# Transformer blocks with latent, differential and sparse attention plus gated feed-forward layers

A Trainium2 kernel in Tile, and a series of changes to it. Each change is traced through the code, then its result is given.

The kernel keeps the activations as eight [128, 512] tiles and streams the blocks that `weight` loads through the tags "raw", "hi" and "lo", so that `mm3` forms each of their products from three float32r matmuls of high and low parts. In Mixer1, `inputs` builds the latent-attention operands and the shared tables; `run` then steps through 28 attention units, scoring unit n, transposing unit n-1 and multiplying unit n-2 by its values, while PLAN names the generators whose pieces fill the gaps. TensorE multiplies and transposes into four PSUM tags of two tiles each; ScalarE and VectorE evacuate and split, GpSimd takes SBUF-only additions and multiplications, and DRAM scratch tiles move data across partitions. Tile derives all semaphores from the accesses, so what the author has to get right is the program order and the number of slots of each tag. A tile holds its slot from its first write until its last access.

## The inputs

The reference program's inputs, by name, type and shape:

~~~text
x: float32 [1, 512, 1024]
ffn_norm_g: float32 [2, 2, 1024]
ffn_w_gate: float32 [2, 2, 1024, 2816]
ffn_w_up: float32 [2, 2, 1024, 2816]
ffn_w_down: float32 [2, 2, 2816, 1024]
mix_norm_g: float32 [2, 1024]
w_in: float32 [2, 1024, 2488]
mla_q_norm_g: float32 [2, 256]
mla_w_uq: float32 [2, 256, 384]
mla_kv_norm_g: float32 [2, 128]
mla_w_ukv: float32 [2, 128, 512]
diff_lambda: float32 [2, 4, 32]
diff_norm_g: float32 [2, 64]
nsa_cmp_pos: float32 [2, 2, 32, 64]
nsa_cmp_w1: float32 [2, 2, 2048, 256]
nsa_cmp_b1: float32 [2, 2, 256]
nsa_cmp_w2: float32 [2, 2, 256, 64]
nsa_gate_b: float32 [2, 24]
w_out: float32 [2, 1024, 1024]
final_norm_g: float32 [1024]
c_2: float32 [1, 1024]
ctx_2: float32 [1, 256, 1024]
c_ctx_2: float32 [1024]
ada_w_2: float32 [1, 1024, 9216]
ada_b_2: float32 [1, 9216]
norm1_w_2: float32 [1, 1024]
ffn1_w1_2: float32 [1, 1024, 2816]
ffn1_w3_2: float32 [1, 1024, 2816]
ffn1_w2_2: float32 [1, 2816, 1024]
norm2_w_2: float32 [1, 1024]
w_in_2: float32 [1, 1024, 3616]
ret_decay_f_2: float32 [1, 4]
ret_decay_b_2: float32 [1, 4]
ret_norm_w_2: float32 [1, 512]
gla_gate_w_f_2: float32 [1, 16, 256]
gla_gate_b_f_2: float32 [1, 256]
gla_gate_w_b_2: float32 [1, 16, 256]
gla_gate_b_b_2: float32 [1, 256]
gla_norm_w_2: float32 [1, 512]
w_out_2: float32 [1, 1024, 1024]
norm3_w_2: float32 [1, 1024]
ffn2_w1_2: float32 [1, 1024, 2816]
ffn2_w3_2: float32 [1, 1024, 2816]
ffn2_w2_2: float32 [1, 2816, 1024]
final_norm_w_2: float32 [1024]
~~~

## The kernel

This version passes the check below. Parts that the changes do not touch are left out, as marked.

~~~python
import math
from contextlib import ExitStack
import numpy as np
import concourse.bass as bass
import concourse.tile as tile
from concourse import mybir
F32 = mybir.dt.float32
F32R = mybir.dt.float32r
I32 = mybir.dt.int32
AF = mybir.ActivationFunctionType
ALU = mybir.AluOpType
AX = mybir.AxisListType
P = 128
T = 512
D = 1024
KB = D // P
DFF = 2816
NF = DFF // P
CHUNKS = ((0, 8), (8, 16), (16, 22))
EPS = 1e-6
NEG = -1e30
TC = 256
# ... lines 23 to 27 left out
def _col(v):
    return np.ascontiguousarray(np.asarray(v).reshape(-1, P).T)
# ... lines 30 to 34 left out
def _first_cols():
    ar = np.arange
    dq, dk, dv, nq, nkv, ng = 416, 672, 928, 1184, 1696, 2464
    def kv(t, c, g):
        return nkv + ((t * 2 + c) * 2 + g) * 64
# ... lines 40 to 52 left out
    da = np.concatenate([32 * m + ar(16) for m in range(8)])
    blocks = [k3, vc, k1, k2, a0, a0 + 32, a1, a1 + 32, ckv, cq[:128], cq[128:],
              dq + da, dq + da + 16, dk + da, dk + da + 16]
    tok = np.concatenate([dv + ar(256), kv(1, 1, 0) + ar(64), kv(1, 1, 1) + ar(64),
# ... lines 57 to 59 left out
    def __init__(self):
        self.cols, self.off, self.n = [], {}, 0
# ... lines 62 to 68 left out
def layout(inp):
# ... lines 70 to 86 left out
    uq = f["mla_w_uq"].reshape(2, 256, 4, 96)
    ro = np.arange(32)
    uqc = np.concatenate([uq[..., :64].reshape(2, 256, 256), uq[..., 64:].reshape(2, 256, 128),
                          uq[..., 64 + np.roll(ro, 16)].reshape(2, 256, 128)], axis=2)
    a["uq"] = np.ascontiguousarray(uqc.reshape(2, 2, P, 512).transpose(0, 2, 1, 3))
    ukv = f["mla_w_ukv"].reshape(2, 128, 4, 128)
# ... lines 93 to 103 left out
    for l in range(2):
        vec.add(f"qn{l}", _col(f["mla_q_norm_g"][l]))
        vec.add(f"kvn{l}", _col(f["mla_kv_norm_g"][l]))
        vec.add(f"dn{l}", np.tile(f["diff_norm_g"][l], 2)[:, None])
# ... lines 108 to 143 left out
def layout_second(f, a, vec):
# ... lines 145 to 151 left out
    a["win2_tok"] = np.ascontiguousarray(
        np.stack([w[:, t].reshape(4, 2, P, 512).transpose(0, 2, 1, 3) for t in tok]))
    for n, k in (("g1", "ffn1_w1_2"), ("u1", "ffn1_w3_2"), ("d1", "ffn1_w2_2"),
                 ("g2", "ffn2_w1_2"), ("u2", "ffn2_w3_2"), ("d2", "ffn2_w2_2")):
        a[n] = _blk(f[k][0])
# ... lines 157 to 193 left out
class Net:
    COMMON = {"act": (1024, 10), "f": (1024, 8), "x": (512, 8), "r1": (512, 2), "r2": (512, 2),
              "sm": (512, 2), "oo": (512, 2), "acc": (512, 1), "sq": (512, 2), "rb": (512, 1),
              "raw": (512, 4), "hi": (512, 4), "lo": (512, 4)}
    FIRST = {"m": (1024, 4), "ro": (1024, 1), "hl": (1024, 2), "pt0": (768, 1), "pt1": (768, 1),
             "pt2": (1024, 1), "p": (1280, 4)}
    SECOND = {"g": (1024, 11), "h2": (512, 8)}
    PSUM = {"s": 2, "t": 2, "o": 2, "j": 2}
    def __init__(self, ctx, tc, d, off, out):
        self.tc, self.nc, self.d, self.off, self.out = tc, tc.nc, d, off, out
        ent = ctx.enter_context
        self.const = ent(tc.tile_pool(name="const", bufs=1))
        self.ap = ent(tc.tile_pool(name="ap", bufs=1))
        self.ps = ent(tc.tile_pool(name="ps", bufs=1, space=bass.MemoryType.PSUM))
        self.dp = ent(tc.tile_pool(name="dp", bufs=1, space=bass.MemoryType.DRAM))
# ... lines 209 to 212 left out
    def stage(self, tags):
        self.mix.close()
        self.tags = tags
        self.mp = self.mix.enter_context(self.tc.tile_pool(name=self.nm("mix"), bufs=1))
# ... lines 217 to 219 left out
    def psum(self, tag):
        return self.ps.tile([P, T], F32, tag=tag, name=self.nm(tag), bufs=self.PSUM[tag])
    def g(self, tag, *shape, dt=F32):
        pool = self.ap if tag in self.COMMON else self.mp
        words, bufs = self.COMMON.get(tag) or self.tags[tag]
        assert int(np.prod(shape[1:])) <= words
        return pool.tile(list(shape), dt, tag=tag, name=self.nm(tag), bufs=bufs)
    def small(self, tag, *shape, dt=F32, bufs=2):
        return self.ap.tile(list(shape), dt, tag=tag, name=self.nm(tag), bufs=bufs)
    def dram(self, *shape):
        return self.dp.tile(list(shape), F32, name=self.nm("dram"))
    def vcol(self, name, i):
        o, n = self.off[name]
        assert i < n
        return self.vec[:, o + i:o + i + 1]
    def vcols(self, name):
        o, n = self.off[name]
        return self.vec[:, o:o + n]
    def setup(self):
        nc, d = self.nc, self.d
        self.x = [self.g("x", P, T) for i in range(KB)]
        self.vec = self.const.tile([P, d["vec"].shape[1]], F32, name="vec")
# ... lines 242 to 244 left out
        self.one = self.const.tile([P, P], F32, name="one")
        nc.vector.memset(self.one, 1.0)
        self.eps = self.const.tile([P, 1], F32, name="eps")
        nc.vector.memset(self.eps, EPS)
    def setup_first(self):
        nc, d = self.nc, self.d
        for k in ("ident", "half", "cmask", "cneg"):
            t = self.const.tile(list(d[k].shape), F32, name=k)
            nc.sync.dma_start(t, d[k])
            setattr(self, k, t)
    def weight(self, src, shape):
        nc = self.nc
        a, b = shape
        step = max(1, 512 // b)
        hs, ls = [], []
        for i in range(0, a, step):
            n = min(step, a - i)
            raw = self.g("raw", P, n, b)
            hi = self.g("hi", P, n, b, dt=F32R)
            lo = self.g("lo", P, n, b, dt=F32R)
            nc.sync.dma_start(raw, src[:, i:i + n, :])
            nc.scalar.copy(hi, raw)
            self.lo[0].tensor_tensor(lo, raw, hi.bitcast(F32), op=ALU.subtract)
            self.lo = self.lo[1:] + self.lo[:1]
            hs += [hi[:, k, :] for k in range(n)]
            ls += [lo[:, k, :] for k in range(n)]
        return hs, ls
    def mm3(self, ps, sh, sl, mh, ml, first=True, last=True):
        mm = self.nc.tensor.matmul
        mm(ps, sh, mh, start=first, stop=False)
        mm(ps, sh, ml, start=False, stop=False)
        mm(ps, sl, mh, start=False, stop=last)
    def mmk(self, ps, w, act, cols=slice(None), part=None):
        nk = len(w[0])
        for k in range(*(part or (0, nk))):
            a = act[k]
            self.mm3(ps, w[0][k][:, cols], w[1][k][:, cols], a[:, 0, :], a[:, 1, :], k == 0, k == nk - 1)
    def split(self, dst_hi, dst_lo, src):
        self.nc.scalar.copy(dst_hi, src)
        self.nc.vector.tensor_sub(dst_lo, src, dst_hi.bitcast(F32))
    def split_scaled(self, dst_hi, dst_lo, src, g):
        self.nc.scalar.activation(dst_hi, src, AF.Copy, scale=g)
        self.nc.vector.scalar_tensor_tensor(dst_lo, src, g, dst_hi.bitcast(F32),
                                            op0=ALU.mult, op1=ALU.subtract)
    def col_sums(self, sums, ones, tag="j", w=T):
        n = ones.shape[-1]
        pc = self.psum(tag)
        for i in range(w // P):
            for k, m in enumerate(sums):
                self.nc.tensor.matmul(pc[:, n * i:n * (i + 1)], m[:, P * i:P * (i + 1)], ones,
                                      start=k == 0, stop=k == len(sums) - 1)
        return pc[:, 0:n * (w // P)]
    def rsqrt_col(self, src, n):
        nc = self.nc
        r = self.small("rc", P, src.shape[-1], bufs=6)
        nc.scalar.activation(r, src, AF.Sqrt, bias=self.eps, scale=1.0 / n)
        nc.vector.reciprocal(r, r)
        return r
    def spread(self, r, out, tag="j", parts=1):
        w = r.shape[-1] // parts * P
        m = P // parts
        ps = self.psum(tag)[:, 0:w]
        for i in range(w // P):
            for k in range(parts):
                c = parts * i + k
                self.nc.tensor.matmul(ps[m * k:m * (k + 1), P * i:P * (i + 1)],
                                      r[:, c:c + 1].to_broadcast((P, m)), self.ident, start=True, stop=True)
        rb = self.g(out, P, T)[:, 0:w]
        self.nc.scalar.copy(rb, ps)
        return rb
    def rsqrt(self, sums, n, out, w=T, tag="j"):
        return self.spread(self.rsqrt_col(self.col_sums(sums, self.one[:, 0:1], tag, w), n), out, tag)
    def sq_acc(self, st, src, first, key="acc"):
# ... lines 318 to 321 left out
        else:
            sq = self.g("sq", P, T)
            nc.scalar.activation(sq, src, AF.Square)
            nc.gpsimd.tensor_tensor(st[key], st[key], sq, op=ALU.add)
    def prep(self, o, gname, st):
        if o == 0:
# ... lines 328 to 338 left out
    def ffn(self, wg, wu, wd, streams):
        nc = self.nc
        def gated(s, pg, pu, fl):
            n = s["n"]
            sg = self.g("r2", P, n)
            if s["rb"] is not None:
                gt = self.g("r1", P, n)
                nc.vector.tensor_mul(gt, pg, s["rb"])
                nc.scalar.activation(sg, gt, AF.Silu)
            else:
                nc.scalar.activation(sg, pg, AF.Silu)
# ... lines 350 to 352 left out
            self.split(ff[:, 0, :], ff[:, 1, :], av)
            fl.append(ff)
        wait = []
        for c, (f0, f1) in enumerate(CHUNKS):
            fs = [[] for s in streams]
            for f in range(f0, f1):
                g = self.weight(wg[f], (KB, P))
                u = self.weight(wu[f], (KB, P))
                for s, fl in zip(streams, fs):
                    pg, pu = s["pgu"]()
                    late = s.get("late")
                    if late and f == 0:
# ... lines 365 to 367 left out
                        late[0]()
                        wait = [late[1], lambda s=s, pg=pg, pu=pu, fl=fl: gated(s, pg, pu, fl)]
                        continue
                    self.mmk(pg, g, s["act"])
# ... lines 372 to 374 left out
                    self.mmk(pu, u, s["act"])
                    gated(s, pg, pu, fl)
                self.hook()
            for o in range(KB):
                w = self.weight(wd[o][:, f0:f1, :], (f1 - f0, P))
                if c == 0 and o < 2:
                    self.hook()
                for s, fl in zip(streams, fs):
                    po = s["pd"]()
                    self.mmk(po, w, fl)
                    s["upd"](o, po, c == len(CHUNKS) - 1)
    def ffn_first(self, idx, st, after):
        nc = self.nc
        s = {}
        def upd(o, po, last):
            t = self.g("sq", P, T)
            nc.vector.scalar_tensor_tensor(t, po, 0.5, s["rb"], op0=ALU.mult, op1=ALU.mult)
            if last:
# ... lines 393 to 398 left out
        def spread():
            s["rb"] = self.spread(s["rc"], "rb")
# ... lines 401 to 405 left out
            self.nc.sync.dma_start(self.out[i], self.x[i])
class Mixer1:
    OFF = (0, 128, 384, 768)
    GROUPS = ((2, 3), (1,), (0,))
    def __init__(self, net, l, st, after):
        self.z, self.l, self.st, self.after = net, l, st, after
        self.nc, self.d = net.nc, net.d
        self.lam_init = 0.8 - 0.6 * math.exp(-0.3 * l)
    def run(self):
        z, nc, d = self.z, self.nc, self.d
        z.lo = [nc.gpsimd, nc.vector]
        self.t32 = z.g("m", P, 2, T)
        nc.sync.dma_start(self.t32, d["tab32"])
        self.xs = z.dram(KB, P, T)
        for o in range(KB):
            nc.sync.dma_start(self.xs[o], z.x[o])
        self.o_mla, self.o_diff, self.o_nsa = [None] * 2, [None] * 2, [None] * 4
        self.vst = [None] * 4
        self.dd, self.dq = [None] * 2, [None] * 2
        self.sp = [{}, {}]
        self.late = []
        self.inputs()
        units = self.mla() + self.diff() + self.nsa(0) + self.nsa(1)
        gens = dict(k=self.sparse_keys(), c0=self.compress(0), c1=self.compress(1), x=self.load())
        for b in range(4):
            gens[f"v{b}"] = self.values(b)
        for g in range(2):
            gens[f"q{g}"] = self.sparse_queries(g)
            gens[f"n{g}"] = self.nsa_cmp(g)
            gens[f"d{g}"] = self.diff_block(g)
        for o in range(KB):
            gens[f"a{o}"] = self.out(0, o)
        for p in range(2):
            for pr in range(4):
                gens["bc"[p] + f"o{pr}"] = self.out(1 + p, pr)
        for n in range(len(units) + 2):
            get = lambda i: units[i] if 0 <= i < len(units) else None
            slots = (self.PLAN.get(n, "") + "|||").split("|")[:4]
            self.step(get(n), get(n - 1), get(n - 2), get(n + 1),
                      [[gens[f] for f in s.split()] for s in slots])
        for pr in range(4):
            next(gens[f"co{pr}"], None)
        for g in gens.values():
            assert next(g, None) is None
        z.lo = [nc.vector]
    PLAN = {0: "v0|||k", 1: "k|k v0|k|v1", 2: "q0|v1||q0", 3: "q0|q0||c0",
            4: "c0|c0|c0|c0 v2", 5: "c0|v2|c0", 6: "c0||c1|c0", 7: "c1|c1|c1|v3", 8: "c1|v3|c1", 9: "c1|||q1",
            10: "c1|||q1", 11: "q1|q1", 12: "n0|n0|n0|x d0", 13: "|||n0", 14: "|||d1 a0", 15: "|||a1",
            16: "|||a2", 17: "|||a3", 18: "|||a4", 19: "|||", 20: "n1|n1|n1|", 21: "n1|||a5", 22: "", 23: "|||a6",
            24: "|||bo0", 25: "|||", 26: "|||bo1", 27: "|||a7", 28: "bo2|||", 29: "bo3|||"}
    def step(self, m, t, v, nxt, fill):
        z = self.z
        def fills(k):
            for g in fill[k]:
                next(g)
        if nxt is not None and nxt.get("load"):
            nxt["load"]()
        if m is not None:
            m["p"], m["sc"] = z.g("p", P, 1280), z.small("sc", P, 12, bufs=6)
            self.score(m, 3)
            self.score(m, 2)
            self.recip(m, 2)
        if v is not None and v.get("value"):
            v["value"](v)
        fills(0)
        for k, i in ((0, 1), (1, 0), (2, None)):
            if t is not None and t.get("value"):
                self.transpose_p(t, k)
            if m is not None and i is not None:
                self.score(m, i)
                if i == 0:
                    self.recip(m, 0)
            fills(k + 1)
        late, self.late = self.late, []
        for f in late:
            f()
    def proj(self, b, tag="j"):
        z = self.z
        w = z.weight(self.d["win"][self.l, b], (KB, P))
        ps = z.psum(tag)
        z.mmk(ps, w, self.st["act"])
        return ps
    def keep(self, src, rows=P):
        z, nc = self.z, self.nc
        hl = z.g("hl", rows, 2, T, dt=F32R)
        z.split(hl[:, 0, :], hl[:, 1, :], src)
        t = z.dram(2, rows, T)
        nc.sync.dma_start(t.rearrange("s p t -> p s t"), hl.bitcast(F32))
        return t
    def rope_pair(self, pa, pb, c, s, scale=None):
        z, nc = self.z, self.nc
        o = z.g("ro", P, 2, T)
        t1, t2 = z.g("r1", P, T), z.g("r2", P, T)
        nc.vector.tensor_mul(t1, pa, c)
        nc.vector.tensor_mul(t2, pb, s)
        nc.gpsimd.tensor_tensor(o[:, 0, :], t1, t2, op=ALU.subtract)
        yield
        t3, t4 = z.g("r1", P, T), z.g("r2", P, T)
        nc.vector.tensor_mul(t3, pb, c)
        nc.vector.tensor_mul(t4, pa, s)
        nc.gpsimd.tensor_tensor(o[:, 1, :], t3, t4, op=ALU.add)
        if scale is not None:
            nc.gpsimd.tensor_tensor(o, o, scale.unsqueeze(1).to_broadcast((P, 2, T)), op=ALU.mult)
        yield
        t = z.dram(4, P, T)
        hl = [z.g("hl", P, 2, T, dt=F32R) for _ in range(2)]
        z.split(hl[0], hl[1], o)
        for k in range(2):
            nc.sync.dma_start(t[2 * k:2 * k + 2].rearrange("s p t -> p s t"), hl[k].bitcast(F32))
        return t
    @staticmethod
    def now(gen):
        while True:
            try:
                next(gen)
            except StopIteration as e:
                return e.value
    def sigmoid(self, dst, src):
        nc = self.nc
        nc.scalar.activation(dst, src, AF.Exp, scale=-1.0)
        nc.vector.tensor_scalar(dst, dst, 1.0, None, op0=ALU.add)
        nc.vector.reciprocal(dst, dst)
    def values(self, b):
        z, nc = self.z, self.nc
        ps = self.proj(15 + b)
        t = z.g("x", P, T)
        nc.vector.tensor_mul(t, ps, self.rb)
        yield
        pt = z.psum("j")
        for i in range(4):
            nc.tensor.transpose(pt[:, P * i:P * (i + 1)], t[:, P * i:P * (i + 1)], z.ident)
        self.vst[b] = v = z.g("f", P, 4, 2, P, dt=F32R)
        z.split(v[:, :, :, 0:64], v[:, :, :, 64:128], pt.rearrange("p (i e d) -> p i e d", i=4, e=2))
        yield
    def load(self):
        z, nc = self.z, self.nc
        z.x = [z.g("x", P, T) for o in range(KB)]
        for o in range(KB):
            nc.sync.dma_start(z.x[o], self.xs[o])
        yield
# ... lines 546 to 595 left out
        c = 0
        for j in self.GROUPS[k]:
            pt[j] = (t, c)
            c += T - P * j
    def pv(self, po, pt, v, first, last):
        for j in range(4):
            t, c = pt[j]
            n = T - P * j
            for k in range(2):
                self.nc.tensor.matmul(po[:, P * j:], v(j), t[:, k, c:c + n],
                                      start=first and j == 0 and k == 0, stop=last and j == 3 and k == 1)
    def fold(self, dst, po, rows):
        nc = self.nc
        t = self.z.g("r1", 64, T)
        nc.scalar.copy(t, po[64:128])
        nc.vector.tensor_add(dst[rows], po[0:64], t)
    def out_block(self, src):
        z = self.z
        a = z.g("act", P, 2, T, dt=F32R)
        z.split(a[:, 0, :], a[:, 1, :], src)
        return a
    def inputs(self):
        z, nc, d, l = self.z, self.nc, self.d, self.l
        act = self.st["act"]
        c32, s32 = self.t32[:, 0, :], self.t32[:, 1, :]
        w8 = z.weight(d["win"][l, 8], (KB, P))
        w9 = z.weight(d["win"][l, 9], (KB, P))
        p8, p9 = z.psum("j"), z.psum("j")
        z.mmk(p8, w8, act, part=(0, KB - 1))
        z.mmk(p9, w9, act, part=(0, KB - 1))
        z.mmk(p8, w8, act, part=(KB - 1, KB))
        z.mmk(p9, w9, act, part=(KB - 1, KB))
        rc = z.rsqrt_col(z.col_sums([self.st["acc"]], z.one[:, 0:1], "o"), D)
        p10 = self.proj(10, "t")
        rb = self.rb = z.spread(rc, "rb", "o")
        ck = z.g("r1", P, T)
        nc.vector.tensor_mul(ck, p8, rb)
        sqk = z.g("sq", P, T)
        nc.scalar.activation(sqk, ck, AF.Square)
        def scaled(src, g):
            a = z.g("f", P, 2, T, dt=F32R)
            z.split_scaled(a[:, 0, :], a[:, 1, :], src, g)
            return a
        ak = scaled(ck, z.vcol(f"kvn{l}", 0))
        cq, sqs = [], []
        def query(ps, b):
            c = z.g("r2", P, T)
            nc.vector.tensor_mul(c, ps, rb)
            s = z.g("x", P, T)
            nc.scalar.activation(s, c, AF.Square)
            cq.append(scaled(c, z.vcol(f"qn{l}", b)))
            sqs.append(s)
        query(p9, 0)
        query(p10, 1)
        w = z.weight(d["win_misc"][l], (KB, 88))
        ps = z.psum("t")
        rkc = z.rsqrt_col(z.col_sums([sqk], z.one[:, 0:1], "s"), 128)
        z.mmk(ps[0:88], w, act)
        rk = z.spread(rkc, "x", "s")
        k0, k1 = z.g("r1", 32, T), z.g("r2", 32, T)
        nc.vector.tensor_mul(k0, ps[0:32], c32[0:32])
        nc.vector.scalar_tensor_tensor(k1, ps[32:64], z.vcol("sign16", 0)[0:32], s32[0:32],
                                       op0=ALU.mult, op1=ALU.mult)
        nc.gpsimd.tensor_tensor(k0, k0, k1, op=ALU.add)
        nc.gpsimd.tensor_tensor(k0, k0, rb[0:32], op=ALU.mult)
        self.kr = self.keep(k0, 32)
        gt = z.g("r1", 24, T)
        nc.vector.tensor_mul(gt, ps[64:88], rb[0:24])
        wk = z.weight(d["ukv"][l].unsqueeze(1), (1, 512))
        self.kn, self.qn = [], []
        for b in range(2):
            ps = z.psum("j")
            z.mmk(ps, wk, [ak], cols=slice(P * b, P * (b + 1)))
            t = z.g("r1", P, T)
            nc.vector.tensor_mul(t, ps, rk)
            self.kn.append(self.keep(t))
        self.vm = [z.g("x", P, 4, P, dt=F32R) for _ in range(4)]
        for i in range(4):
            ps = z.psum("o")[:, 0:256]
            q = slice(P * i, P * (i + 1))
            z.mm3(ps, ak[:, 0, q], ak[:, 1, q], wk[0][0][:, 256:512], wk[1][0][:, 256:512])
            z.split_scaled(self.vm[i][:, :, 0:64], self.vm[i][:, :, 64:128],
                           ps.rearrange("p (h d) -> p h d", h=4), rkc[:, i:i + 1])
        rqc = z.rsqrt_col(z.col_sums(sqs, z.one[:, 0:1], "s"), 256)
        pa = self.proj(11, "t")
        rq = z.spread(rqc, "x", "s")
        wq = z.weight(d["uq"][l], (2, 512))
        for b in range(2):
            ps = z.psum("j")
            z.mmk(ps, wq, cq, cols=slice(P * b, P * (b + 1)))
            t = z.g("r1", P, T)
            nc.vector.tensor_mul(t, ps, rq)
            self.qn.append(self.keep(t))
        p1, p2 = z.psum("j"), z.psum("j")
        z.mmk(p1, wq, cq, cols=slice(256, 384))
        z.mmk(p2, wq, cq, cols=slice(384, 512))
        t1, t2 = z.g("r1", P, T), z.g("r2", P, T)
        nc.vector.tensor_mul(t1, p1, c32)
        nc.vector.scalar_tensor_tensor(t2, p2, z.vcol("sign16", 0), s32, op0=ALU.mult, op1=ALU.mult)
        nc.gpsimd.tensor_tensor(t1, t1, t2, op=ALU.add)
        nc.gpsimd.tensor_tensor(t1, t1, rq, op=ALU.mult)
        self.qr = self.keep(t1)
        pb = self.proj(12, "t")
        self.dd[0] = self.now(self.rope_pair(pa, pb, c32, s32, rb))
        pg = z.psum("s")
        for i in range(4):
            nc.tensor.transpose(pg[:, 24 * i:24 * i + 24], gt[:, P * i:P * (i + 1)], z.ident[0:24, 0:24])
        gb = z.small("gb", P, 24, bufs=1)
        nc.sync.dma_start(gb, d["gate_b"][l].partition_broadcast(P))
        self.gate = z.small("gate", P, 4, 24, bufs=1)
        nc.vector.tensor_tensor(self.gate, pg[:, 0:96].rearrange("p (i g) -> p i g", i=4),
                                gb.unsqueeze(1).to_broadcast((P, 4, 24)), op=ALU.add)
        self.sigmoid(self.gate, self.gate)
        self.diff_consts()
        self.nsa_tables()
        pa = self.proj(13, "t")
        pb = self.proj(14, "t")
        self.dd[1] = self.now(self.rope_pair(pa, pb, c32, s32, rb))
    def mla(self):
        z, nc = self.z, self.nc
        f = lambda v: v.bitcast(F32)
        units = []
        st = {}
        for h in range(4):
            hp, e = h // 2, h % 2
            def load(h=h, hp=hp, e=e):
                q = z.g("f", P, 2, T, dt=F32R)
                k = z.g("f", P, 2, T, dt=F32R)
                src = lambda t, a, b: t[:, a:b, :].rearrange("s p t -> p s t")
                nc.sync.dma_start(f(q[0:64]), src(self.qn[hp], 64 * e, 64 * e + 64))
                nc.sync.dma_start(f(q[64:96]), src(self.qr, 32 * h, 32 * h + 32))
                nc.sync.dma_start(f(k[0:64]), src(self.kn[hp], 64 * e, 64 * e + 64))
                nc.sync.dma_start(f(k[64:96]), src(self.kr, 0, 32))
                st[h] = q, k
            def mm(ps, i, w, h=h):
                q, k = st[h]
                z.mm3(ps, q[0:96, 0, P * i:P * (i + 1)], q[0:96, 1, P * i:P * (i + 1)],
                      k[0:96, 0, 0:w], k[0:96, 1, 0:w])
            def value(u, h=h, hp=hp, e=e):
                if e == 0:
                    st["o", hp] = z.g("oo", P, T)
                po = z.psum("o")
                self.pv(po, u["pt"], lambda j: self.vm[j][:, h, :], True, True)
                self.fold(st["o", hp], po, slice(64 * e, 64 * e + 64))
                if e == 1:
                    self.o_mla[hp] = self.out_block(st["o", hp])
            units.append(dict(load=load, mm=mm, scale=96 ** -0.5, post=self.scale_p, value=value))
        units[0]["load"]()
        units[0]["load"] = None
        return units
    def diff_consts(self):
        z, nc, d, l = self.z, self.nc, self.d, self.l
        lt = z.small("lt", P, 4, 32, bufs=1)
        nc.sync.dma_start(lt.rearrange("p a d -> p (a d)"), d["lam"][l].partition_broadcast(P))
        lp = z.small("lp", P, 2, 32, bufs=1)
        l4 = lt.rearrange("p (a b) d -> p a b d", b=2)
        nc.vector.tensor_tensor(lp, l4[:, :, 0, :], l4[:, :, 1, :], op=ALU.mult)
        lam = self.lam = z.small("lam", P, 4, bufs=1)
        nc.vector.tensor_reduce(lam[:, 0:2], lp, axis=AX.X, op=ALU.add)
        nc.scalar.activation(lam[:, 0:2], lam[:, 0:2], AF.Exp)
        nc.vector.tensor_sub(lam[:, 2:3], lam[:, 0:1], lam[:, 1:2])
        nc.vector.tensor_scalar(lam[:, 2:3], lam[:, 2:3], self.lam_init, None, op0=ALU.add)
        nc.vector.tensor_scalar(lam[:, 3:4], z.vcol(f"dn{l}", 0), 1.0 - self.lam_init, None, op0=ALU.mult)
    def diff(self):
        z, nc = self.z, self.nc
        units = []
        st = {}
        for h in range(4):
            hp, e = h // 2, h % 2
            def load(h=h):
                tl = []
                for b, order in ((0, (0, 0, 1)), (1, (0, 1, 0))):
                    s = z.g("f", P, 2, T, dt=F32R)
                    for r, hl in enumerate(order):
                        for m in range(2):
                            p0 = 16 * (2 * h + m)
                            nc.sync.dma_start(s[32 * r:32 * r + 32, m, :].bitcast(F32),
                                              self.dd[b][2 * hl:2 * hl + 2, p0:p0 + 16, :])
                    tl.append(s)
                st["t", h] = tl
            def unit(m, h=h):
                def mm(ps, i, w):
                    tl = st["t", h]
                    nc.tensor.matmul(ps, tl[0][0:96, m, P * i:P * (i + 1)], tl[1][0:96, m, 0:w],
                                     start=True, stop=True)
                return dict(mm=mm, scale=32 ** -0.5)
            u0, u1 = unit(0), unit(1)
            u0["load"] = load
            u0["post"] = lambda u, i: None
            def post(u, i, u0=u0):
                self.scale_p(u, i, self.lam[:, 2:3])
                a = self.cols(i)
                p0 = u0["p"]
                nc.vector.scalar_tensor_tensor(p0[:, a], p0[:, a], u0["sc"][:, 8 + i:9 + i], u["p"][:, a],
                                               op0=ALU.mult, op1=ALU.subtract)
            def value(u, h=h, hp=hp, e=e):
                if e == 0:
                    st["o", hp] = z.g("oo", P, T)
                po = z.psum("o")
                self.pv(po, u["pt"], lambda j: self.vst[hp][:, j, e, :], True, True)
                o = st["o", hp]
                self.fold(o, po, slice(64 * e, 64 * e + 64))
                if e == 1:
                    sq = z.g("sq", P, T)
                    nc.scalar.activation(sq, o, AF.Square)
                    def norm():
                        rc = z.rsqrt_col(z.col_sums([sq], z.half[:, 0:P:64]), 64)
                        rd = z.spread(rc, "sq", parts=2)
                        nc.vector.scalar_tensor_tensor(o, o, self.lam[:, 3:4], rd, op0=ALU.mult, op1=ALU.mult)
                    self.late.append(norm)
                    st["r", hp] = o
            u1["post"] = post
            u1["value"] = value
            u1["from"] = u0
            units += [u0, u1]
        self.diff_o = st
        return units
    def diff_block(self, hp):
        self.o_diff[hp] = self.out_block(self.diff_o["r", hp])
        yield
    def nsa_tables(self):
        z, nc, d = self.z, self.nc, self.d
        self.t64 = z.g("m", P, 2, T)
        nc.sync.dma_start(self.t64, d["tab64"])
        for k in range(2):
            nc.gpsimd.tensor_tensor(self.t64[:, k, :], self.t64[:, k, :], self.rb, op=ALU.mult)
        self.kc = z.small("kc", P, 2, 32, dt=F32R, bufs=1)
        self.kcl = z.small("kcl", 64, 2, 32, dt=F32R, bufs=1)
        self.vc = z.small("vc", P, 2, P, dt=F32R, bufs=1)
        nc.vector.memset(self.kc.bitcast(F32), 0.0)
        nc.vector.memset(self.kcl.bitcast(F32), 0.0)
    def sparse_keys(self):
        pa = self.proj(2)
        yield
        pb = self.proj(3)
        self.dk = yield from self.rope_pair(pa, pb, self.t64[:, 0, :], self.t64[:, 1, :])
        yield
    def sparse_queries(self, g):
        pa = self.proj(4 + 2 * g)
        yield
        pb = self.proj(5 + 2 * g)
        self.dq[g] = yield from self.rope_pair(pa, pb, self.t64[:, 0, :], self.t64[:, 1, :])
        yield
    def compress(self, c):
        z, nc, d, l = self.z, self.nc, self.d, self.l
        cn, sn = self.t64[:, 0, :], self.t64[:, 1, :]
        gr = lambda g: slice(64 * g, 64 * g + 64)
        ps = self.proj(c)
        if c == 0:
            t1, u = z.g("r1", P, T), z.g("r2", P, T)
            nc.vector.tensor_mul(t1, ps, cn)
            for q in range(4):
                if q == 2:
                    yield
                nc.vector.scalar_tensor_tensor(u[32 * q:32 * q + 32], ps[32 * (q ^ 1):32 * (q ^ 1) + 32],
                                               -1.0 if q % 2 == 0 else 1.0, sn[32 * q:32 * q + 32],
                                               op0=ALU.mult, op1=ALU.mult)
        yield
        fl = z.g("ro", P, 16, 2, 31)
        for par in range(2):
            for g in range(2):
                for h in range(2):
                    pick = lambda v: v[:, 16 * h:16 * h + 496].rearrange("p (n s) -> p s n", s=16)[:, par:16:2, :]
                    dst = fl[64 * par:64 * par + 64, 8 * h:8 * h + 8, g, :]
                    if c == 1:
                        nc.vector.tensor_tensor(dst, pick(ps[gr(g)]), pick(self.rb[gr(par)]), op=ALU.mult)
                    else:
                        (nc.vector, nc.gpsimd)[h].tensor_tensor(dst, pick(t1[gr(g)]), pick(u[gr(g)]), op=ALU.add)
            yield
        pos = z.vcols(f"pos{l}{c}")
        f2 = fl.rearrange("p k g n -> p k (g n)")
        fh = [z.g("hl", P, 16, 62, dt=F32R) for _ in range(2)]
        nc.vector.tensor_tensor(f2, f2, pos.unsqueeze(2).to_broadcast((P, 16, 62)), op=ALU.add)
        z.split(fh[0], fh[1], f2)
        yield
        ps = z.psum("j")[0:62, 0:256]
        for q in range(4):
            if q == 2:
                yield
            w = z.weight(d["cmp1"][l, c, q], (4, 256))
            for k in range(4):
                kb = 4 * q + k
                z.mm3(ps, fh[0][:, kb, :], fh[1][:, kb, :], w[0][k], w[1][k], kb == 0, kb == 15)
        b1 = z.g("r1", 62, 256)
        nc.sync.dma_start(b1, d["cmp_b1"][l, c].partition_broadcast(62))
        nc.vector.tensor_add(b1, ps, b1)
        sg = z.g("r2", 62, 256)
        self.sigmoid(sg, b1)
        nc.vector.tensor_mul(b1, b1, sg)
        yield
        ph = z.psum("j")
        for h in range(2):
            nc.tensor.transpose(ph[:, 62 * h:62 * h + 62], b1[:, P * h:P * (h + 1)], z.ident[0:62, 0:62])
        w2 = z.weight(d["cmp2"][l, c], (2, P))
        if c == 0:
            hT = z.g("hl", P, 2, 124, dt=F32R)
            z.split(hT[:, 0], hT[:, 1], ph[:, 0:124])
            yield
# ... lines 894 to 900 left out
        else:
            hR = z.g("hl", P, 2, 2, 2, 4, 32, dt=F32R)
            nc.gpsimd.memset(hR.bitcast(F32), 0.0)
            for h in range(2):
# ... lines 905 to 917 left out
    def nsa_cmp(self, g):
# ... lines 919 to 921 left out
        for h in range(4):
            for i in range(4):
                o = ps[:, (4 * h + i) * 32:(4 * h + i + 1) * 32]
                nc.tensor.matmul(o, qs[h][:, P * i:P * (i + 1)], self.kc[:, g, :], start=True, stop=False)
                nc.tensor.matmul(o, qs[h][0:64, P * i:P * (i + 1)], self.kcl[:, g, :], start=False, stop=True)
        s = z.g("sq", P, 4, P)
        s3 = s.rearrange("p h (i n) -> p (h i) n", n=32)
        cneg = z.cneg.unsqueeze(1).to_broadcast((P, 4, P))
# ... lines 930 to 943 left out
        nc.vector.tensor_tensor(m4, m4, gate, op=ALU.mult)
        si = z.g("sq", P, 4, 4, 32)
        nc.vector.tensor_tensor(si, s.rearrange("p h (i n) -> p i h n", n=32),
                                m4.rearrange("p h i -> p i h").unsqueeze(3).to_broadcast((P, 4, 4, 32)), op=ALU.mult)
# ... lines 948 to 955 left out
    def nsa(self, g):
        z, nc = self.z, self.nc
        st = self.sp[g]
        units = []
        def load():
            dk5 = self.dk.rearrange("s (k g i) t -> s g i k t", k=2, g=2)
            kst, klo = z.g("m", P, 2, T, dt=F32R), z.g("m", 64, 2, T, dt=F32R)
            for ab in range(2):
                for dup in range(2):
                    r = 64 * dup + 32 * ab
                    nc.sync.dma_start(kst[r:r + 32].bitcast(F32), dk5[ab, g])
                nc.sync.dma_start(klo[32 * ab:32 * ab + 32].bitcast(F32), dk5[2 + ab, g])
            st["k"], st["l"] = kst, klo
            st["q"] = []
            for hp in range(2):
                q2 = z.g("f", P, 2, T, dt=F32R)
                for e in range(2):
                    h = 2 * hp + e
                    nc.sync.dma_start(q2[:, e, :].bitcast(F32), self.dq[g][:, 32 * h:32 * h + 32, :])
                    st["q"].append(q2[:, e, :])
        for hh in range(4):
            for k in range(2):
                hp, e, h = hh // 2, hh % 2, 4 * g + hh
                def mm(ps, i, w, hh=hh, k=k):
                    q = st["q"][hh]
                    nc.tensor.matmul(ps, q[:, P * i:P * (i + 1)], st["k"][:, k, 0:w], start=True, stop=False)
                    nc.tensor.matmul(ps, q[0:64, P * i:P * (i + 1)], st["l"][:, k, 0:w], start=False, stop=True)
                def post(u, i, h=h, k=k):
                    c = 3 * h + 1 + k
                    self.scale_p(u, i, self.gate[:, i, c:c + 1])
                def value(u, hh=hh, k=k, e=e, hp=hp):
                    if k == 0:
                        st["po"] = z.psum("o")
                    po = st["po"]
                    self.pv(po, u["pt"], lambda j: self.vst[2 + k][:, j, g, :], k == 0, False)
                    if k == 0:
                        return
                    r = slice(32 * hh, 32 * hh + 32)
                    for c in range(2):
                        nc.tensor.matmul(po, self.vc[r, g, :], st["c"][r, c, :], start=False, stop=c == 1,
                                         tile_position=(32 * hh, 0))
                    if e == 0:
                        st["o", hp] = z.g("oo", P, T)
                    self.fold(st["o", hp], po, slice(64 * e, 64 * e + 64))
                    if e == 1:
                        self.o_nsa[2 * g + hp] = self.out_block(st["o", hp])
                units.append(dict(mm=mm, scale=0.125, post=post, value=value,
                                  load=load if hh == 0 and k == 0 else None))
        return units
class Block2:
    def __init__(self, net):
        self.z, self.nc, self.d = net, net.nc, net.d
        z, nc = net, net.nc
        self.mods = z.const.tile([P, 112], F32, name="mods")
        self.sc = z.const.tile([P, 2, KB], F32, name="silu_c")
# ... lines 1011 to 1015 left out
    def ada_piece(self, i):
        z, nc = self.z, self.nc
        j, q = i // 4, i % 4
        raw = z.g("hl", P, 2, T)
        nc.sync.dma_start(raw, self.d["ada"][j, q])
        nv = 2 if j < 10 else 1
        if q == 0:
            self.acc = z.g("ro", P, 2, T)
        for k in range(2):
            for v in range(nv):
# ... lines 1026 to 1041 left out
    def ada_finish(self):
        z, nc = self.z, self.nc
        t = z.const.tile([P, 10, KB], F32, name="modcols")
# ... lines 1045 to 1056 left out
    def modulate(self, src, rb, v, n, tile):
# ... lines 1058 to 1060 left out
        for o in range(KB):
            t = z.g("r1", P, w)
            nc.vector.scalar_tensor_tensor(t, src(o), self.cols[v, n + 1][:, o:o + 1], rb,
                                           op0=ALU.mult, op1=ALU.mult)
# ... lines 1065 to 1075 left out
    def norm_ctx(self, n):
        z, nc = self.z, self.nc
        acc = z.g("sm", P, TC)
        for o in range(KB):
            if o == 0:
                nc.scalar.activation(acc, self.cx[o], AF.Square)
            else:
                sq = z.g("sq", P, TC)
                nc.scalar.activation(sq, self.cx[o], AF.Square)
                nc.vector.tensor_add(acc, acc, sq)
        rb = z.rsqrt([acc], D, "oo", TC)
        return self.modulate(lambda o: self.cx[o], rb, 1, n, self.cact)
    def run(self, st):
# ... lines 1089 to 1097 left out
        one = z.one[:, 0:1]
        c1 = z.rsqrt_col(z.col_sums([st["acc"]], one, "o"), D)
        cg = z.small("rc", P, 4, bufs=6)
        nc.vector.tensor_mul(cg, z.col_sums([st["accg"]], one, "o"), c1)
        nc.vector.tensor_mul(cg, cg, c1)
        c2 = z.rsqrt_col(cg, D)
        nc.vector.tensor_mul(c2, c2, c1)
        r2 = z.spread(c2, "r2", "o")
        r1 = z.spread(c1, "rb", "o")
        h = self.modulate(lambda o: z.x[o], r2, 0, 0, self.act)
        for o in range(KB):
            nc.gpsimd.tensor_tensor(z.x[o], z.x[o], r1, op=ALU.mult)
        st2 = {}
        self.swiglu("1", h, hc, 2, lambda o: z.sq_acc(st2, z.x[o], o == 0))
# ... lines 1112 to 1121 left out
        for o in range(KB):
            t = z.g("r1", P, T)
            nc.vector.scalar_tensor_tensor(t, z.x[o], z.vcol("final2", o), rb, op0=ALU.mult, op1=ALU.mult)
            nc.sync.dma_start(z.out[o], t)
    def swiglu(self, k, h, hc, gate, after):
# ... lines 1127 to 1132 left out
        def cupd(o, po, last):
            nc.vector.scalar_tensor_tensor(self.cx[o], po, self.cols[1, gate][:, o:o + 1],
                                           self.cx[o], op0=ALU.mult, op1=ALU.add)
        streams = [dict(n=T, act=h, rb=None, upd=upd, ftile=lambda: z.g("f", P, 2, T, dt=F32R),
                        pgu=lambda: (z.psum("s"), z.psum("t")), pd=lambda: z.psum("o"))]
        if hc is not None:
            def cpgu():
                t = z.psum("j")
                return t[:, 0:TC], t[:, TC:2 * TC]
            streams.insert(0, dict(n=TC, act=hc, rb=None, upd=cupd,
                                   ftile=lambda: z.g("g", P, 2, TC, dt=F32R),
                                   pgu=cpgu, pd=lambda: z.psum("j")[:, 0:TC]))
        z.ffn(d["g" + k], d["u" + k], d["d" + k], streams)
class Mixer2:
    def __init__(self, blk, h, hc, after):
        self.b, self.z, self.nc, self.d = blk, blk.z, blk.nc, blk.d
        self.h, self.hc, self.after = h, hc, after
    def proj(self, i, lat=True, ctx=False):
        z = self.z
        w = z.weight(self.d["win2"][i], (KB, P))
        pc = pl = None
        if ctx:
            pc = z.psum("j")[:, 0:TC]
            z.mmk(pc, w, self.hc)
        if lat:
            pl = z.psum("s" if i % 2 == 0 else "t")
            z.mmk(pl, w, self.h)
        return pl, pc
# ... lines 1161 to 1193 left out
    def gate(self, i):
        z, nc = self.z, self.nc
        ps, _ = self.proj(i)
        t = z.g("x", P, T)
        nc.scalar.activation(t, ps, AF.Silu)
# ... lines 1199 to 1214 left out
    def rope(self, pa, pb, tab):
        z, nc = self.z, self.nc
        t1, t2 = z.g("r1", P, T), z.g("r2", P, T)
        nc.vector.tensor_mul(t1, pa, tab[:, 0, :])
        nc.vector.tensor_mul(t2, pb, tab[:, 1, :])
# ... lines 1220 to 1223 left out
        for e in range(2):
            r = slice(64 * e, 64 * e + 64)
            f = z.g("sq", P, T)
            nc.gpsimd.tensor_tensor(f[0:64], t1[r], t2[r], op=ALU.subtract)
            nc.gpsimd.tensor_tensor(f[64:128], t3[r], t4[r], op=ALU.add)
# ... lines 1229 to 1527 left out
def kernel(**inputs):
# ... lines 1529 to 1534 left out
    for name, v in arrays.items():
        key = f"in_{name}_dram"
        feed[key] = v
        d[name] = nc.dram_tensor(key, v.shape, mybir.dt.from_np(v.dtype), kind="ExternalInput").ap()
    out = nc.dram_tensor("out_0_dram", (KB, P, T), F32, kind="ExternalOutput").ap()
# ... lines 1540 to 1545 left out
~~~

## The check

Each version is built for the chip and then run in the instruction-level simulator with its race detector on. The run must end, and the outputs must be finite and agree with the reference within bounds. A version can fail by a data race (a PSUM bank conflict among them), a semaphore race, a deadlock, NaN or inf, wrong values, a read of memory that it has not written, or a refusal by the build. The simulator fills memory that was never written with NaN and refuses most reads of bytes that still belong to an earlier tile. Tile gives a tile its slot at its first write; tiles of one tag take their slots in the order in which the code first writes them, while other ready work may be reordered; a deadlock over slots is found when the kernel is built.

## Change 1, to the kernel above

~~~diff
--- before.py
+++ after.py
@@ -851,7 +851,7 @@
                                                -1.0 if q % 2 == 0 else 1.0, sn[32 * q:32 * q + 32],
                                                op0=ALU.mult, op1=ALU.mult)
         yield
-        fl = z.g("ro", P, 16, 2, 31)
+        fl = z.g("m", P, 16, 2, 31)
         for par in range(2):
             for g in range(2):
                 for h in range(2):
@@ -864,7 +864,7 @@
             yield
         pos = z.vcols(f"pos{l}{c}")
         f2 = fl.rearrange("p k g n -> p k (g n)")
-        fh = [z.g("hl", P, 16, 62, dt=F32R) for _ in range(2)]
+        fh = [z.g("p", P, 16, 62, dt=F32R) for _ in range(2)]
         nc.vector.tensor_tensor(f2, f2, pos.unsqueeze(2).to_broadcast((P, 16, 62)), op=ALU.add)
         z.split(fh[0], fh[1], f2)
         yield
~~~

In compress, the tile fl moves from tag "ro" to tag "m", and the two fh tiles move from tag "hl" to tag "p". Two things are to be checked: whether the four slots of "m" still serve t32, t64, both fl tiles and the kst and klo tiles of nsa without a cycle of waits, and whether the four slots of "p" serve fh beside the units' live m["p"] tiles.

The tag "m" has four slots of 1024 words, and `fl` takes 16·2·31 = 992. First writes come in the order t32, t64, c0's `fl` (step 4), c1's `fl` (step 7), then kst and klo, which unit 12's load writes in step 11. t32 is last read by the rope_pair of `self.dd[1]` in inputs. Each `fl` is last read by the `z.split` into its `fh`, in steps 4 and 7. In step 11 only t64 still has readers to come, in q1, so three slots are open to two tiles. In step 19 the next pair has the third slot and t64's.

"p" has four slots of 1280 words. c0's `fh` lives from the end of step 4 through step 5, beside the p of units 4 and 5. c1's `fh` lives from step 7 through step 8, beside units 6 and 7. When unit 8 wants its p, the outstanding readers are `mm3` on `fh` and work on units 6 and 7; none takes anything from unit 8, so they finish and a slot opens.

Verdict: it passes the check.

Result: the version passed the check.

## Change 2, on top of change 1

~~~diff
--- before.py
+++ after.py
@@ -424,9 +424,9 @@
         self.dd, self.dq = [None] * 2, [None] * 2
         self.sp = [{}, {}]
         self.late = []
-        self.inputs()
+        gens = dict(k=self.sparse_keys(), c0=self.compress(0), c1=self.compress(1), x=self.load())
+        self.inputs(gens["c0"], gens["c1"])
         units = self.mla() + self.diff() + self.nsa(0) + self.nsa(1)
-        gens = dict(k=self.sparse_keys(), c0=self.compress(0), c1=self.compress(1), x=self.load())
         for b in range(4):
             gens[f"v{b}"] = self.values(b)
         for g in range(2):
@@ -448,10 +448,10 @@
         for g in gens.values():
             assert next(g, None) is None
         z.lo = [nc.vector]
-    PLAN = {0: "v0|||k", 1: "k|k v0|k|v1", 2: "q0|v1||q0", 3: "q0|q0||c0",
-            4: "c0|c0|c0|c0 v2", 5: "c0|v2|c0", 6: "c0||c1|c0", 7: "c1|c1|c1|v3", 8: "c1|v3|c1", 9: "c1|||q1",
-            10: "c1|||q1", 11: "q1|q1", 12: "n0|n0|n0|x d0", 13: "|||n0", 14: "|||d1 a0", 15: "|||a1",
-            16: "|||a2", 17: "|||a3", 18: "|||a4", 19: "|||", 20: "n1|n1|n1|", 21: "n1|||a5", 22: "", 23: "|||a6",
+    PLAN = {0: "c1|||c1", 1: "c1|||v0", 2: "c1|v0||k", 3: "k|k|k|",
+            4: "|||q0", 5: "", 6: "q0|q0|q0|", 7: "|||v1", 8: "|||", 9: "v1|||v2", 10: "|||", 11: "v2|||v3",
+            12: "v3|n0|n0|n0 x q1", 13: "|||q1", 14: "n0|q1|q1|d0 d1", 15: "|||a0",
+            16: "|||a1", 17: "|||a2", 18: "|||a3", 19: "|||", 20: "n1|n1|n1|", 21: "n1|||a4", 22: "|||a5", 23: "|||a6",
             24: "|||bo0", 25: "|||", 26: "|||bo1", 27: "|||a7", 28: "bo2|||", 29: "bo3|||"}
     def step(self, m, t, v, nxt, fill):
         z = self.z
@@ -614,7 +614,7 @@
         a = z.g("act", P, 2, T, dt=F32R)
         z.split(a[:, 0, :], a[:, 1, :], src)
         return a
-    def inputs(self):
+    def inputs(self, c0, c1):
         z, nc, d, l = self.z, self.nc, self.d, self.l
         act = self.st["act"]
         c32, s32 = self.t32[:, 0, :], self.t32[:, 1, :]
@@ -647,11 +647,14 @@
             sqs.append(s)
         query(p9, 0)
         query(p10, 1)
+        self.nsa_tables()
         w = z.weight(d["win_misc"][l], (KB, 88))
         ps = z.psum("t")
         rkc = z.rsqrt_col(z.col_sums([sqk], z.one[:, 0:1], "s"), 128)
         z.mmk(ps[0:88], w, act)
+        next(c0)
         rk = z.spread(rkc, "x", "s")
+        next(c0)
         k0, k1 = z.g("r1", 32, T), z.g("r2", 32, T)
         nc.vector.tensor_mul(k0, ps[0:32], c32[0:32])
         nc.vector.scalar_tensor_tensor(k1, ps[32:64], z.vcol("sign16", 0)[0:32], s32[0:32],
@@ -659,7 +662,7 @@
         nc.gpsimd.tensor_tensor(k0, k0, k1, op=ALU.add)
         nc.gpsimd.tensor_tensor(k0, k0, rb[0:32], op=ALU.mult)
         self.kr = self.keep(k0, 32)
-        gt = z.g("r1", 24, T)
+        gt = z.g("sq", 24, T)
         nc.vector.tensor_mul(gt, ps[64:88], rb[0:24])
         wk = z.weight(d["ukv"][l].unsqueeze(1), (1, 512))
         self.kn, self.qn = [], []
@@ -669,6 +672,7 @@
             t = z.g("r1", P, T)
             nc.vector.tensor_mul(t, ps, rk)
             self.kn.append(self.keep(t))
+            next(c0)
         self.vm = [z.g("x", P, 4, P, dt=F32R) for _ in range(4)]
         for i in range(4):
             ps = z.psum("o")[:, 0:256]
@@ -676,9 +680,11 @@
             z.mm3(ps, ak[:, 0, q], ak[:, 1, q], wk[0][0][:, 256:512], wk[1][0][:, 256:512])
             z.split_scaled(self.vm[i][:, :, 0:64], self.vm[i][:, :, 64:128],
                            ps.rearrange("p (h d) -> p h d", h=4), rkc[:, i:i + 1])
+        next(c1)
         rqc = z.rsqrt_col(z.col_sums(sqs, z.one[:, 0:1], "s"), 256)
         pa = self.proj(11, "t")
         rq = z.spread(rqc, "x", "s")
+        next(c1)
         wq = z.weight(d["uq"][l], (2, 512))
         for b in range(2):
             ps = z.psum("j")
@@ -695,8 +701,12 @@
         nc.gpsimd.tensor_tensor(t1, t1, t2, op=ALU.add)
         nc.gpsimd.tensor_tensor(t1, t1, rq, op=ALU.mult)
         self.qr = self.keep(t1)
+        next(c1)
         pb = self.proj(12, "t")
+        next(c0)
         self.dd[0] = self.now(self.rope_pair(pa, pb, c32, s32, rb))
+        next(c0)
+        next(c0)
         pg = z.psum("s")
         for i in range(4):
             nc.tensor.transpose(pg[:, 24 * i:24 * i + 24], gt[:, P * i:P * (i + 1)], z.ident[0:24, 0:24])
@@ -707,9 +717,11 @@
                                 gb.unsqueeze(1).to_broadcast((P, 4, 24)), op=ALU.add)
         self.sigmoid(self.gate, self.gate)
         self.diff_consts()
-        self.nsa_tables()
         pa = self.proj(13, "t")
+        next(c0)
+        next(c1)
         pb = self.proj(14, "t")
+        next(c0)
         self.dd[1] = self.now(self.rope_pair(pa, pb, c32, s32, rb))
     def mla(self):
         z, nc = self.z, self.nc
@@ -840,7 +852,7 @@
         z, nc, d, l = self.z, self.nc, self.d, self.l
         cn, sn = self.t64[:, 0, :], self.t64[:, 1, :]
         gr = lambda g: slice(64 * g, 64 * g + 64)
-        ps = self.proj(c)
+        ps = self.proj(c, "o")
         if c == 0:
             t1, u = z.g("r1", P, T), z.g("r2", P, T)
             nc.vector.tensor_mul(t1, ps, cn)
~~~

The change runs all of compress(0) and half of compress(1) inside inputs, with nsa_tables earlier, gt under "sq", compress's projection in PSUM tag "o", and a new PLAN. Two things are to be checked: whether "r1" and "r2" can serve k0, k1 and t while compress(0) holds t1 and u, and whether klo gets an "m" slot although sparse_queries(1) reads t64 until step 14.

"r1" and "r2" have two slots each. `ck` and the two `c` tiles of query are finished with once they are squared and scaled. The first `next(c0)` then writes `t1` in "r1" and `u` in "r2"; their last readers are in the fourth, at the end of the second pass of the loop over `self.kn`. Beside `t1`, the other "r1" slot serves k0 until `self.keep(k0, 32)` has split it, then each pass's `t` until `self.keep(t)` has. gt sits in "sq". Beside `u` stands k1, last read by the add into k0. While `t1` and `u` live, neither tag has three live tiles.

"m" is first written in the order t32, t64, the two `fl`, kst, klo. inputs runs nine steps of c0 and four of c1, so both `fl` are split into their `fh` there, and `self.dd[1]` ends t32's use. Unit 12's load in step 11 thus meets one live tile, t64, which q1's rope_pair reads in steps 13 and 14. Three of the four slots are open to kst and klo, and neither waits for t64.

Verdict: it passes the check.

Result: the version passed the check.

## Change 3, on top of change 2

~~~diff
--- before.py
+++ after.py
@@ -852,7 +852,7 @@
         z, nc, d, l = self.z, self.nc, self.d, self.l
         cn, sn = self.t64[:, 0, :], self.t64[:, 1, :]
         gr = lambda g: slice(64 * g, 64 * g + 64)
-        ps = self.proj(c, "o")
+        ps = self.proj(c)
         if c == 0:
             t1, u = z.g("r1", P, T), z.g("r2", P, T)
             nc.vector.tensor_mul(t1, ps, cn)
~~~

The projection at the start of compress goes back from PSUM tag "o" to the default tag "j". Two things are to be checked: whether compress(0) can hold its ps in one of the two "j" slots between its first two steps in inputs, and whether the query products, p1 and p2 included, can get "j" slots while compress(1) still holds its ps.

Before the first `next(c0)`, the tag "j" has held p8 and p9, read by `nc.vector.tensor_mul(ck, p8, rb)` and by `query(p9, 0)`. compress(0) takes one of the two slots for its `ps`. Between its first two steps stands only `rk = z.spread(rkc, "x", "s")`, which uses tag "s". The second step makes the last reads of `ps`, so both slots are open when the products for `self.kn` begin.

compress(1) writes its `ps` after the vm loop and reads it in its second and third steps, the third after `self.qr = self.keep(t1)`. In that span four query products pass through the other slot. Each of the two for `self.qn` is released by `nc.vector.tensor_mul(t, ps, rq)`. p1 follows. p2 is written in the code before p1 is read, so it waits; but p1's reader, `nc.vector.tensor_mul(t1, p1, c32)`, needs p1, c32 and an "r1" slot, and compress(0)'s `t1` has left that tag. It does not need p2, so p1 is released and p2 proceeds.

Verdict: it passes the check.

Result: the version passed the check.

## Change 4, to the kernel above

~~~diff
--- before.py
+++ after.py
@@ -448,10 +448,10 @@
         for g in gens.values():
             assert next(g, None) is None
         z.lo = [nc.vector]
-    PLAN = {0: "v0|||k", 1: "k|k v0|k|v1", 2: "q0|v1||q0", 3: "q0|q0||c0",
-            4: "c0|c0|c0|c0 v2", 5: "c0|v2|c0", 6: "c0||c1|c0", 7: "c1|c1|c1|v3", 8: "c1|v3|c1", 9: "c1|||q1",
-            10: "c1|||q1", 11: "q1|q1", 12: "n0|n0|n0|x d0", 13: "|||n0", 14: "|||d1 a0", 15: "|||a1",
-            16: "|||a2", 17: "|||a3", 18: "|||a4", 19: "|||", 20: "n1|n1|n1|", 21: "n1|||a5", 22: "", 23: "|||a6",
+    PLAN = {0: "c1|||c1", 1: "c1|||v0", 2: "c1|v0||k", 3: "k|k|k|",
+            4: "|||q0", 5: "", 6: "q0|q0|q0|", 7: "|||v1", 8: "|||", 9: "v1|||v2", 10: "|||", 11: "v2|||v3",
+            12: "n0|n0|n0|x v3", 13: "|||n0 q1", 14: "|||q1", 15: "q1|q1||d0 d1 a0",
+            16: "|||a1", 17: "|||a2", 18: "|||a3", 19: "|||", 20: "n1|n1|n1|", 21: "n1|||a4", 22: "|||a5", 23: "|||a6",
             24: "|||bo0", 25: "|||", 26: "|||bo1", 27: "|||a7", 28: "bo2|||", 29: "bo3|||"}
     def step(self, m, t, v, nxt, fill):
         z = self.z
~~~

Only PLAN is replaced, so the fill generators run in a different order and at different steps, while inputs stays as it was. Two things are to be checked: whether PLAN, with the closing loop of run, advances compress(0) and compress(1) far enough to write kc, kcl and vc before nsa_cmp and value read them, and whether the "x" tile of values(3) can be released when load asks for eight.

The new PLAN names no c0, and c1 four times in steps 0 to 2. The closing `assert next(g, None) is None` resumes each generator once, and a bare `yield` satisfies it. So c0 makes one step and c1 five; nothing reaches kc, kcl or vc. That would leave kc and kcl at zero and vc unwritten, but the build stops first. values(3)'s `t` is read by transposes that need none of load's eight tiles, so "x" closes no circle itself.

c1's fourth step, in step 2, fills both "hl" slots with `fh`; their readers, `z.mm3(ps, fh[0]...`, stand in the closing loop. sparse_keys needs "hl" in step 3 to split its `o`, so it keeps the one "ro" slot. q0's `o` in step 6 waits for "ro", and q0's t1 and t3 hold both "r1" slots. Unit 5's fold in step 7 waits for "r1". Unit 7's `sq` in step 9 needs that fold, and norm's `z.col_sums([sq]...` writes a "j" tile from it. The closing `ps` is a later "j" tile and must follow. `fh` is never released, and the circle is closed.

Verdict: it deadlocks.

Result: the version deadlocked.

~~~text
DeadlockException: Deadlock detected!
Tile kc_2983_13133 (needed by I-13136, InstMemset from kernel.py::825) is waiting for a slot of tag 'kc' of pool 'ap' (bufs=1); all of that tag's slots are held by kc_794_3648.
Tile kcl_2984_13134 (needed by I-13137, InstMemset from kernel.py::826) is waiting for a slot of tag 'kcl' of pool 'ap' (bufs=1); all of that tag's slots are held by kcl_795_3649.
Tile lam_2981_13123 (needed by I-13128, InstTensorScalarPtr from kernel.py::758) is waiting for a slot of tag 'lam' of pool 'ap' (bufs=1); all of that tag's slots are held by lam_792_3638.
Tile hl_931_4198 (needed by I-4200, InstTensorCopy from kernel.py::283) is waiting for a slot of tag 'hl' of pool 'mix_9' (bufs=2); all of that tag's slots are held by hl_878_3981, hl_879_3982.
[cut]
~~~

## Change 5, on top of change 2

~~~diff
--- before.py
+++ after.py
@@ -662,7 +662,7 @@
         nc.gpsimd.tensor_tensor(k0, k0, k1, op=ALU.add)
         nc.gpsimd.tensor_tensor(k0, k0, rb[0:32], op=ALU.mult)
         self.kr = self.keep(k0, 32)
-        gt = z.g("sq", 24, T)
+        gt = z.g("r1", 24, T)
         nc.vector.tensor_mul(gt, ps[64:88], rb[0:24])
         wk = z.weight(d["ukv"][l].unsqueeze(1), (1, 512))
         self.kn, self.qn = [], []
@@ -852,7 +852,7 @@
         z, nc, d, l = self.z, self.nc, self.d, self.l
         cn, sn = self.t64[:, 0, :], self.t64[:, 1, :]
         gr = lambda g: slice(64 * g, 64 * g + 64)
-        ps = self.proj(c, "o")
+        ps = self.proj(c)
         if c == 0:
             t1, u = z.g("r1", P, T), z.g("r2", P, T)
             nc.vector.tensor_mul(t1, ps, cn)
~~~

The tile gt returns from tag "sq" to tag "r1", and compress's projection returns from PSUM tag "o" to "j". Two things are to be checked: whether the two "r1" slots serve every later tile while gt lives until its transposes into pg and compress(0) holds t1, and whether "j" serves the query products, p1 and p2 included, while compress(1) holds its ps.

The first `next(c0)` puts `t1` in one of two "r1" slots; k0 takes the other until `self.keep(k0, 32)` has split it, then gt takes it until the transposes into `pg`. The `t` of the first `self.kn` pass therefore finds both held. `t1` is freed by c0's third and fourth steps, which stand later in the code but read only `t1` and `u` and write `fl`, third of four in "m". Nothing there needs `t`, so they run and `t` gets the slot. From there one slot beside gt suffices: each later `t`, the `t1` made from p1, the rope tiles of `self.dd[0]` and c0's `b1` follow one another, each released by readers that need no later "r1" tile.

In "j", c0's `ps` is read out by its second step, before the `self.kn` products. c1's `ps` holds one slot from its first step to its third, after `self.qr` is kept. The two `self.qn` products, p1 and p2 pass through the other. p2 waits for `nc.vector.tensor_mul(t1, p1, c32)`, which does not read p2.

Verdict: it passes the check.

Result: the version passed the check.

## Change 6, to the kernel above

~~~diff
--- before.py
+++ after.py
@@ -647,6 +647,7 @@
             sqs.append(s)
         query(p9, 0)
         query(p10, 1)
+        self.nsa_tables()
         w = z.weight(d["win_misc"][l], (KB, 88))
         ps = z.psum("t")
         rkc = z.rsqrt_col(z.col_sums([sqk], z.one[:, 0:1], "s"), 128)
~~~

A call of nsa_tables is added in inputs after the two query calls, and the existing later call stays. Two things are to be checked: whether the single slots of kc, kcl and vc can pass from the first call's tiles to the second's with every reader using the second's, and whether the four "m" slots serve t32, two t64 tiles and the later kst and klo.

Each call of nsa_tables makes new kc, kcl and vc tiles under tags with `bufs=1`. The first call's kc and kcl are touched only by their two memsets, because no line between the calls uses `self.kc` or `self.kcl`. Their slots open when those memsets end, and the second call's memsets take them. The first vc is never written, so it never takes a slot. `self.kc`, `self.kcl` and `self.vc` are rebound before inputs returns, while compress, nsa_cmp and value run only from the step loop on. Every reader therefore gets the second tiles.

In "m" the first writes are t32, the first t64, the second t64, then kst and klo in step 11. `self.rb` exists before the first call, and the first t64 is accessed only by its DMA and the two gpsimd multiplications. t32 ends with `self.dd[1]`. In step 11 only the second t64 has readers to come, in q1, so kst and klo have three slots to draw from. The pair of step 19 takes the third one and the second t64's.

Verdict: it passes the check.

Result: the version passed the check.
